# A change to a kernel

A Trainium2 kernel in raw Bass. Each change is traced through the code before it is run; then its result is given, and at the end why.

## The inputs

From the reference program:

~~~python
D_MODEL = 1024
BATCH = 1
SEQ = 1024
DEPTH = 2
DEC_BATCH = 1
DEC_SEQ = 32
PAST_LEN = 1024
CHUNK = 64
Q_BLOCK = 128
N_EVEN = (DEPTH + 1) // 2
N_ODD = DEPTH // 2
MLA_HEADS = 8
MLA_Q_LORA = 256
MLA_KV_LORA = 128
MLA_NOPE = 64
MLA_ROPE = 32
MLA_V = 64
ROPE_THETA = 10000.0
MLA_SCALE = (MLA_NOPE + MLA_ROPE) ** -0.5
SWA_HEADS = 8
SWA_KV_HEADS = 2
SWA_HD = 64
WINDOW = 128
WINDOW_CHUNKS = WINDOW // CHUNK
SWA_SCALE = SWA_HD ** -0.5
DSA_HEADS = 8
DSA_KV_HEADS = 2
DSA_HD = 128
IDX_HEADS = 8
IDX_DIM = 64
TOPK_MAX = 256
DSA_SCALE = DSA_HD ** -0.5
IDX_W_SCALE = (IDX_HEADS * IDX_DIM) ** -0.5
EVEN_IN = MLA_Q_LORA + MLA_KV_LORA + MLA_ROPE + (SWA_HEADS + 2 * SWA_KV_HEADS) * SWA_HD
EVEN_OUT = MLA_HEADS * MLA_V + SWA_HEADS * SWA_HD
ODD_IN = (DSA_HEADS + 2 * DSA_KV_HEADS) * DSA_HD + IDX_HEADS * IDX_DIM + IDX_DIM + IDX_HEADS
ODD_OUT = DSA_HEADS * DSA_HD
D_FF = 2816
CONV_W = 3
REL_BUCKETS = 32
REL_MAX_DIST = 1024
REL_HEADS = 8
LN_EPS = 1e-5
~~~

The reference program's inputs, by name, type and shape:

~~~text
x_prompt: float32 [1, 1024, 1024]
x_sample: float32 [1, 32, 1024]
cache_mla_latent: float32 [1, 1, 1024, 128]
cache_mla_kpe: float32 [1, 1, 1024, 32]
cache_swa_k: float32 [1, 1, 128, 2, 64]
cache_swa_v: float32 [1, 1, 128, 2, 64]
cache_dsa_k: float32 [1, 1, 1024, 2, 128]
cache_dsa_v: float32 [1, 1, 1024, 2, 128]
cache_dsa_idx_k: float32 [1, 1, 1024, 64]
state_ffn_conv: float32 [2, 1, 2, 5632]
c_prompt: float32 [1, 1024]
c_sample: float32 [1, 1024]
rel_bias: float32 [32, 8]
w_ada: float32 [2, 1024, 6144]
b_ada: float32 [2, 6144]
ln_mix_g: float32 [2, 1024]
ln_mix_b: float32 [2, 1024]
ln_ffn_g: float32 [2, 1024]
ln_ffn_b: float32 [2, 1024]
w_in_even: float32 [1, 1024, 1184]
g_q_lora: float32 [1, 256]
g_kv_lora: float32 [1, 128]
w_uq: float32 [1, 256, 768]
w_ukv: float32 [1, 128, 1024]
swa_sinks: float32 [1, 8]
w_out_even: float32 [1, 1024, 1024]
w_in_odd: float32 [1, 1024, 2120]
w_out_odd: float32 [1, 1024, 1024]
ffn_w_in: float32 [2, 1024, 5632]
ffn_conv_w: float32 [2, 3, 5632]
ffn_conv_b: float32 [2, 5632]
ffn_w_out: float32 [2, 2816, 1024]
~~~

## The kernel

This version passes the check below. Parts that the changes do not touch are left out, as marked.

~~~python
from contextlib import ExitStack, contextmanager
import numpy as np
import concourse.bass as bass
from concourse import mybir
F32 = mybir.dt.float32
F32R = mybir.dt.float32r
ALU = mybir.AluOpType
ACT = mybir.ActivationFunctionType
AX = mybir.AxisListType
P = 128
D = 1024
KT = D // P
TP, TS = 1024, 32
N = TP + TS
NTOK = 3
NT = N // NTOK
PAST = 1024
CHUNK = 64
NEG = -1e30
# ... lines 20 to 30 left out
NKEYS = TP + PAST + TS
# ... lines 32 to 41 left out
        self.eng, self.sem, self.n, self.extra = eng, sem, 0, 0
    def link(self, ins, standing=None):
        ins.then_inc(self.sem, 1)
        self.n += 1
        self.eng.wait_ge(self.sem, self.extra + self.n)
        if standing:
            self.eng.sem_inc(standing, 1)
    @contextmanager
    def loop(self, rounds, per, first=0):
# ... lines 51 to 60 left out
        sb = self.sb
# ... lines 62 to 73 left out
        self.ps = ctx.enter_context(nc.psum_tensor("ps", [P, 8, 512], F32))
        self.biasd = nc.dram_tensor("rel_scratch", [HEADS, P, REL_LEN], F32, kind="Internal").ap()
    def sb(self, name, shape, ctx=None, dtype=F32):
        return (ctx or self.ctx).enter_context(self.nc.sbuf_tensor("t_" + name, shape, dtype))
    def sem(self, name):
        self.held.append(self.nc.alloc_semaphore(name=name))
        return self.held[-1]
# ... lines 81 to 93 left out
def toeplitz(m, j0, width):
    return bass.AP(m.biasd.tensor, REL_BASE - TP + j0,
                   [[REL_LEN - 1, P], [P * REL_LEN, HEADS], [1, width]])
def start_stage(m):
    nc, d, ps = m.nc, m.d, m.ps
# ... lines 99 to 104 left out
        rows = m.sb("modrows", [P, 2, CW], c)
# ... lines 106 to 114 left out
        S = {n: m.sem(n) for n in names}
# ... lines 116 to 119 left out
            def _(sp):
                for u in range(NB):
                    sp.dma_start(w[:, u], d["wada"][u]).then_inc(wl[u], 16)
                with sp.Fori(1, ROUNDS) as i:
                    for u in range(NB):
                        sp.wait_ge(S["multiplied"], i * NB + (u - NB + 1))
                        sp.dma_start(w[:, u], d["wada"][bass.ds(i * NB + u, 1)]
                                     .rearrange("a p k m -> (a p) k m")).then_inc(wl[u], 16)
# ... lines 128 to 218 left out
def modulate(m, eng, layer, part, only=None):
# ... lines 220 to 227 left out
    nc, ps = m.nc, m.ps
# ... lines 229 to 235 left out
        def _(sp):
            for u in range(2):
                sp.dma_start(w[:, u], wd[u]).then_inc(wl[u], 16)
            with sp.Fori(1, KT // 2) as i:
                for u in range(2):
                    sp.wait_ge(ready, i * BANKS + (u - 1) * NTOK)
                    sp.dma_start(w[:, u], wd[bass.ds(i * 2 + u, 1)]
                                 .rearrange("a p k m -> (a p) k m")).then_inc(wl[u], 16)
        @block.tensor
        def _(pe):
            def tiles(i, first):
                for u in range(2):
                    pe.wait_ge(wl[u], i * 16 + 16)
                    for t in range(NTOK):
                        bank = u * NTOK + t
                        if not first:
                            pe.wait_ge(added, i * BANKS + (bank - BANKS + 1))
                        for k in range(kt):
                            mm = nc.tensor.matmul(ps[:, bank, 0:NT], w[:, u, k], rhs[:, k, t * NT:(t + 1) * NT],
                                                  start=k == 0, stop=k == kt - 1)
                        mm.then_inc(ready, 1)
            tiles(0, True)
            with pe.Fori(1, KT // 2) as i:
                tiles(i, False)
        @block.gpsimd
        def _(pool):
            for k in range(KT):
                nc.gpsimd.tensor_scalar(m.xT[:, k], m.xT[:, k], ALPHA, None, ALU.mult).then_inc(scaled, 1)
        @block.vector
        def _(dve):
            with dve.Fori(0, KT // 2) as i:
                for u in range(2):
                    dve.wait_ge(scaled, i * 2 + (u + 1))
                    for t in range(NTOK):
                        bank = u * NTOK + t
                        dve.wait_ge(ready, i * BANKS + (bank + 1))
                        for s, c0, cn in segments(t):
                            x = m.xT[:, bass.ds(i * 2 + u, 1), t * NT + c0:t * NT + c0 + cn] \
                                .rearrange("p a n -> p (a n)")
                            g = m.mods[:, bass.ds(i * 2 + (gate + u), 1), s:s + 1].rearrange("p a n -> p (a n)")
                            ins = nc.vector.scalar_tensor_tensor(x, ps[:, bank, c0:c0 + cn], g, x, ALU.mult, ALU.add)
                        ins.then_inc(added, 1)
def norm_stage(m, layer, part, split=None, final=False):
    nc, ps = m.nc, m.ps
    tag = f"{layer}{part}"
    names = ("centred", "squared", "summed", "mean", "inv", "root", "chain", "scaled", "shifted", "h", "stored")
    S = {n: m.sem(f"ln{tag}_{n}") for n in names}
# ... lines 283 to 285 left out
        cols = [slice(t * NT, (t + 1) * NT) for t in range(NTOK)]
        with nc.Block() as block:
            @block.tensor
            def _(pe):
                for t in range(NTOK):
                    for k in range(KT):
                        mm = nc.tensor.matmul(ps[:, t, 0:NT], m.ones[:], m.xT[:, k, cols[t]],
                                              start=k == 0, stop=k == KT - 1)
                    mm.then_inc(S["mean"], 1)
                for t in range(NTOK):
                    pe.wait_ge(S["squared"], t + 1)
                    for k in range(KT):
                        mm = nc.tensor.matmul(ps[:, NTOK + t, 0:NT], m.ones[:], m.hT[:, k, cols[t]],
                                              start=k == 0, stop=k == KT - 1)
                    mm.then_inc(S["summed"], 1)
# ... lines 301 to 347 left out
                def _(sp):
                    for k in range(KT):
                        sp.wait_ge(S["shifted"], k + 1)
                        sp.dma_start(m.d["yT"][:, k], m.xT[:, k]).then_inc(S["stored"], 16)
                    sp.wait_ge(S["stored"], 16 * KT)
def wait(eng, sem, value):
    if not isinstance(value, int) or value > 0:
        eng.wait_ge(sem, value)
def row(tile, at):
    if isinstance(at, int):
        return tile[:, at]
    return tile[:, bass.ds(at, 1)].rearrange("p a n -> p (a n)")
# ... lines 360 to 374 left out
    def slot(self, j):
        f = max(f for f in range(4) if self.starts[f] <= j)
        r = j - self.starts[f]
        return r if r else 6 * (f % 2)
    def walk(self):
        tiles = downs = 0
# ... lines 381 to 384 left out
def ffn_stage(m, layer, hh, hl, ctx):
    nc, ps, d = m.nc, m.ps, m.d
# ... lines 387 to 392 left out
    plan = FfnPlan()
# ... lines 394 to 404 left out
    S = {n: m.sem(f"ffn{layer}_{n}") for n in names}
    def rounds(eng, kind, n, body, uniform):
        count = n if kind == "up" else KT // 2
        first = 0 if uniform else 1
# ... lines 409 to 415 left out
    with nc.Block() as block:
# ... lines 417 to 511 left out
        def _(act):
            for k in range(KT):
                nc.scalar.activation(m.xT[:, k], m.xT[:, k], ACT.Copy, scale=ALPHA).then_inc(S["scaled"], 1)
            act.wait_ge(S["zeroed"], 1)
            for kind, j, n, f, tiles, downs in plan.walk():
                if kind == "down":
                    continue
                def body(r):
# ... lines 520 to 529 left out
                    wait(act, S["gated"], at)
# ... lines 531 to 538 left out
        def _(dve):
# ... lines 540 to 548 left out
            for at_item, (kind, j, n, f, tiles, downs) in enumerate(items):
# ... lines 550 to 557 left out
                def up(r):
# ... lines 559 to 562 left out
                    for tap in (1, 2):
                        for half in (1, 0):
                            ins = nc.vector.scalar_tensor_tensor(
# ... lines 566 to 573 left out
                    for s, c0 in enumerate((TP, UW - PAD)):
                        to = m.convo[:, layer, at, 4 * s:4 * s + 4] if isinstance(r, int) else \
# ... lines 576 to 583 left out
                    slot = plan.slot(j + r) if isinstance(r, int) else r + plan.slot(j + 1) - 1
# ... lines 585 to 589 left out
                    for s, (a, e) in enumerate(SEQS):
                        ins = nc.vector.tensor_tensor(pick(sl, a, e), y[:, 0, a + PAD * s:e + PAD * s],
                                                      pick(sh, a, e).bitcast(F32), ALU.subtract)
                    ins.then_inc(S["gated"], 1)
                def down(r):
                    for b in range(2):
                        following(r, b)
                        for t in range(NTOK):
                            bank = b * NTOK + t
                            dve.wait_ge(S["down_ready"], downs * (KT * NTOK) + r * UNITS + (bank + 1))
                            for s, c0, cn in segments(t):
                                cols = slice(t * NT + c0, t * NT + c0 + cn)
# ... lines 602 to 607 left out
                                ins = nc.vector.scalar_tensor_tensor(x, ps[:, bank, c0:c0 + cn], g, x, ALU.mult, ALU.add)
# ... lines 609 to 614 left out
                per = 4 if kind == "up" else 0
# ... lines 616 to 626 left out
class Keys:
    def __init__(self, q0, nq, key_tiles, sample=False, wide=False):
        self.q0, self.nq, self.tiles = q0, nq, key_tiles
        self.nk = sum(t[1] for t in key_tiles)
        self.sample, self.wide = sample, wide
# ... lines 632 to 634 left out
        self.per = 16 if wide else 4
        self.groups = -(-len(key_tiles) // self.per)
        at, self.offsets = 0, []
        for col, size, v in key_tiles:
            self.offsets.append((at, size, v))
            at += size
# ... lines 641 to 653 stand in the diff
    out = m.hT if out is None else out
# ... lines 655 to 661 stand in the diff
    with c:
        qst = m.sb(tag + "qst", [P, 2, P], c)
        prob = m.sb(tag + "prob", [P, 2, max(kb.nk for kb in blocks)], c)
        probT = m.sb(tag + "probT", [P, 2, max(len(kb.tiles) * kb.nq for kb in blocks)], c)
        if osb is None:
            osb = m.sb(tag + "osb", [P, min(2, len(blocks)), HEADS * dv], c)
# ... lines 668 to 706 stand in the diff
                slot(t, 1)
            if first < 3:
                with chain.loop(3, per, first) if chain else eng.Fori(first, 3) as t:
                    slot(t, 0)
                    slot(t, 1)
        def after(p, t, u, k):
            j = u + k
            t, u = t + j // 2, j % 2
            if isinstance(t, int) and t > 3:
                return (p["next"], t - 4, u) if p["next"] else None
            if isinstance(t, int) and t < 0:
                return (p["prev"], t + 4, u) if p["prev"] else None
            return p, t, u
        def count(p, t, u):
            return p["pair"] + t * 2 + u
        with nc.Block() as block:
# ... lines 723 to 728 stand in the diff
                    masked = not kb.sample and not sel
                    banded = kind == "swa" and not kb.sample and p["n"] > 0
                    def body(t):
                        for u in range(2):
                            n = count(p, t, u)
                            wait(pool, S["s_ready"], n - 1)
                            if bias_w:
                                wait(pool, s_free, n - 1)
                                bt = bias_of(t + 4 * u, kb)
                                to = bm[0:nq, u, 0:kb.nk]
                                standing = S["pool_turns"]
                                if sel:
                                    if u == 0 and index:
                                        pool.wait_ge(S["mask_ready"], sel.n + 1)
                                    chain.link(nc.gpsimd.tensor_tensor(to, bt, sel.score[0:nq, 0:kb.nk], ALU.add))
                                else:
                                    chain.link(nc.gpsimd.tensor_copy(to, bt), standing)
                                if masked:
                                    chain.link(nc.gpsimd.memset(bm[0:CHUNK, u, kb.nk - CHUNK:kb.nk], NEG), standing)
# ... lines 748 to 757 stand in the diff
                        with chain.loop(4, per, int(first)) if chain else pool.Fori(int(first), 4) as t:
                            body(t)
            @block.tensor
            def _(pe):
                def scores(p, t, u):
                    kb, n = p["kb"], count(p, t, u)
                    pe.wait_ge(S["q_staged"], n + 1)
                    wait(pe, s_free, n - 1)
                    s = kb.bank(ps, u)
                    for n0 in range(0, kb.nk, 512):
                        n1 = min(kb.nk, n0 + 512)
# ... lines 769 to 771 left out
                def transposes(p, t, u):
                    kb, nq = p["kb"], p["kb"].nq
                    pe.wait_ge(S["p_ready"], count(p, t, u) + 1)
                    for g in range(p["G"]):
                        wait(pe, S["t_moved"], t_group(p, t, u) + (g - len(kb.t_banks) + 1))
# ... lines 777 to 779 left out
                        mm.then_inc(S["t_ready"], 1)
                def values(p, t, u):
                    kb, nq, n = p["kb"], p["kb"].nq, count(p, t, u)
                    pe.wait_ge(S["t_moved"], t_group(p, t, u) + p["G"])
                    wait(pe, S["o_moved"], n if kb.wide else n - 1)
# ... lines 785 to 788 left out
                def outputs(p, first):
                    kb, nq = p["kb"], p["kb"].nq
                    pe.wait_ge(S["o_moved"], p["pair"] + 8)
                    for g in range(OG):
                        wait(pe, S["t_moved"], first + g - len(kb.t_banks) + 1)
                        bank = kb.t_banks[(first + g) % len(kb.t_banks)]
                        for j in range(min(4, OT - 4 * g)):
                            cols = slice((4 * g + j) * P, (4 * g + j + 1) * P)
# ... lines 797 to 826 stand in the diff
            @block.scalar
            def _(act):
                def exps(p, t, u):
                    kb, nq, n = p["kb"], p["kb"].nq, count(p, t, u)
                    act.wait_ge(S["max_ready"], n + 1)
                    wait(act, S["inv_ready"], n - 1)
                    if not bias_w:
                        prev = after(p, t, u, -2)
                        if prev:
                            wait(act, S["t_ready"], t_group(*prev) + prev[0]["G"])
                    src = prob[0:nq, u, 0:kb.nk] if bias_w else kb.bank(ps, u)
# ... lines 838 to 843 left out
                def move(p, t, u):
                    kb, nq = p["kb"], p["kb"].nq
                    for g in range(p["G"]):
                        act.wait_ge(S["t_ready"], t_group(p, t, u) + (g + 1))
                        bank = t_bank(p, t, u, g)
                        part = kb.offsets[g * kb.per:(g + 1) * kb.per]
# ... lines 850 to 854 left out
                        ins.then_inc(S["t_moved"], 1)
                def normed(p, t, u):
# ... lines 857 to 859 left out
                    cols = bass.ds((t + 4 * u) * dv, dv)
                    nc.scalar.activation(osb[0:nq, p["n"] % 2, cols], ps[0:nq, kb.o_banks[u], 0:dv], ACT.Copy,
                                         scale=stat[0:nq, u, 3:4]).then_inc(S["o_moved"], 1)
                def outputs(p, first):
                    kb, nq = p["kb"], p["kb"].nq
                    for g in range(OG):
                        act.wait_ge(S["t_ready"], first + g + 1)
                        bank = kb.t_banks[(first + g) % len(kb.t_banks)]
                        k = min(4, OT - 4 * g)
# ... lines 869 to 896 stand in the diff
                outputs(last, last["end"])
            @block.vector
            def _(dve):
                chain = Chain(dve, S["chain"])
                def maxima(p, t, u):
                    kb, nq, nk, n = p["kb"], p["kb"].nq, p["kb"].nk, count(p, t, u)
                    dve.wait_ge(S["s_ready"], n + 1)
                    s = kb.bank(ps, u)
                    wait(dve, S["p_ready"], n - 1)
                    if sink:
                        chain.link(nc.vector.tensor_copy(stat[0:nq, u, 5:6], m.sinks[0:nq, bass.ds(t + 4 * u, 1)]))
                    if bias_w:
                        prev = after(p, t, u, -2)
                        if prev:
                            wait(dve, S["t_ready"], t_group(*prev) + prev[0]["G"])
                        dve.sem_inc(S["turns"], 1)
# ... lines 913 to 923 left out
                def inverse(p, t, u):
                    nq, n = p["kb"].nq, count(p, t, u)
                    dve.wait_ge(S["p_ready"], n + 1)
                    wait(dve, S["o_moved"], n - 1)
# ... lines 928 to 931 left out
                def select(s, k):
                    sc = s.score[0:s.kb.nq, 0:s.kb.nk]
# ... lines 934 to 936 left out
                def mask(s):
                    sc = s.score[0:s.kb.nq, 0:s.kb.nk]
                    ins = nc.vector.tensor_scalar(sc, sc, TAKEN / 2, NEG, ALU.is_gt, ALU.mult)
                    if not s.kb.sample:
# ... lines 941 to 970 stand in the diff
                    per = 2 * (per + (2 * SEL_ROUNDS if p["select"] else 0))
                    slots(dve, p, lambda t, u: slot(p, t, u), chain, per)
# ... lines 973 to 980 stand in the diff
    nc, ps, d = m.nc, m.ps, m.d
    with ExitStack() as outer:
        lat = m.sb("lat", [P, NKEYS], outer)
        kpe = m.sb("kpe", [P, NKEYS], outer)
# ... lines 985 to 987 left out
        with ExitStack() as mid:
# ... lines 989 to 991 left out
            with ExitStack() as c:
# ... lines 993 to 998 left out
                S = {n: m.sem(n) for n in names}
# ... lines 1000 to 1004 left out
                with nc.Block() as block:
                    @block.sync
                    def _(sp):
                        for k in range(KT):
                            sp.dma_start(w[:, k], d["we"][:, k]).then_inc(S["we_loaded"], 16)
                        sp.wait_ge(S["e_kpe"], 1)
                        sp.wait_ge(S["e_normed"], 1)
                        sp.wait_ge(S["e_moved"], rbase)
                        outs = [(d["latT"][:, 0:TP], lat[:, 0:TP]), (d["latT"][:, TP:N], lat[:, TP + PAST:NKEYS]),
                                (d["kpeT"][:, 0:TP], kpe[R, 0:TP]), (d["kpeT"][:, TP:N], kpe[R, TP + PAST:NKEYS]),
                                (d["swakT"][:, 0:P], ks[:, TP - P:TP]),
                                (d["swakT"][:, P:2 * P], ks[:, TP + TS:SWA_COLS]),
                                (d["swav"][0], vs[:, 7]), (d["swav"][1, 0:P - TS], vs[TS:P, 8]),
                                (d["swav"][1, P - TS:P], vs[0:TS, 9])]
                        for to, src in outs:
                            sp.dma_start(to, src).then_inc(S["e_out"], 16)
                        sp.wait_ge(S["e_out"], 16 * len(outs))
                    @block.scalar
                    def _(act):
# ... lines 1024 to 1042 left out
                        for i in range(9):
                            q = vbase + i
                            act.wait_ge(S["e_ready"], q + 1)
                            rows = P if i < 8 else TS
# ... lines 1047 to 1052 left out
                        nc.scalar.activation(sq[:, 2, TP:N], lat[:, TP + PAST:NKEYS], ACT.Square).then_inc(S["e_squared"], 1)
# ... lines 1054 to 1093 left out
                    def _(dve):
                        chain = Chain(dve, S["e_chain"])
                        dve.wait_ge(S["ec_loaded"], 16 * 5)
                        for j in range(2):
                            for t in range(NTOK):
                                q = rbase + j * NTOK + t
                                dve.wait_ge(S["e_ready"], q + 1)
                                if j == 0:
                                    for s, c0, cn in segments(t):
                                        to = t * NT + c0 if s == 0 else TP + PAST
                                        src = slice(t * NT + c0, t * NT + c0 + cn)
                                        ins = nc.vector.tensor_tensor(kpe[R, to:to + cn], ps[R, q % 8, c0:c0 + cn],
                                                                      rope[R, 0, src], ALU.mult)
                                else:
                                    src = slice(t * NT, (t + 1) * NT)
                                    ins = nc.vector.tensor_tensor(rot[R, src], ps[R, q % 8, 0:NT], rope[R, 1, src], ALU.mult)
# ... lines 1110 to 1125 left out
                        for a, b, r0 in ((0, TP, 0), (TP + PAST, NKEYS, TP)):
                            ins = nc.vector.scalar_tensor_tensor(lat[:, a:b], lat[:, a:b], m.gq[:, 2:3],
                                                                 rs[:, 1, r0:r0 + b - a], ALU.mult, ALU.mult)
                        ins.then_inc(S["e_normed"], 1)
            with ExitStack() as c:
                btile = m.sb("bswa", [P, HEADS, 256], c)
                bl = m.sem("bswa_loaded")
                with nc.Block() as block:
                    @block.sync
                    def _(sp):
                        src = toeplitz(m, TP - P, 256)
                        sp.dma_start(btile[:], src).then_inc(bl, 16)
                        sp.wait_ge(bl, 16)
# ... lines 1139 to 1173 left out
def mla_up(m, part, q, kT, v, wq, wkv, cq, lat, kpe, rope, rot, R):
    nc, ps, d = m.nc, m.ps, m.d
    names = ("w_loaded", "q_ready", "q_moved", "q_rot", "chain", "k_ready", "k_moved")
    S = {n: m.sem(f"up{part}_{n}") for n in names}
    l0, nk = (0, TP) if part == 0 else (TP, N)
    chunks = [(a, min(nk, a + 512)) for a in range(0, nk, 512)]
# ... lines 1180 to 1182 left out
    with nc.Block() as block:
        @block.sync
        def _(sp):
            sp.dma_start(wkv[:], d["wukv"]).then_inc(S["w_loaded"], 16)
            if part == 0:
                sp.dma_start(wq[:], d["wuq"]).then_inc(S["w_loaded"], 16)
        @block.tensor
        def _(pe):
            pe.wait_ge(S["w_loaded"], 32 if part == 0 else 16)
            for n in range(nunits):
                h, t = divmod(n, NTOK)
                cols = slice(t * NT, (t + 1) * NT)
# ... lines 1195 to 1202 left out
            for n in range(kunits + vt):
# ... lines 1204 to 1211 left out
                else:
                    i = n - kunits
                    rows = min(P, nk - i * P)
# ... lines 1215 to 1218 left out
        def _(act):
# ... lines 1220 to 1225 left out
            for n in range(kunits + vt):
# ... lines 1227 to 1232 left out
                else:
                    i = n - kunits
                    rows = min(P, nk - i * P)
# ... lines 1236 to 1238 left out
        def _(pool):
            nc.gpsimd.tensor_copy(kT[R, :, 0:nk], spread(kpe[R, l0:l0 + nk], HEADS))
        @block.vector
        def _(dve):
            chain = Chain(dve, S["chain"])
            for n in range(nunits):
                h, t = divmod(n, NTOK)
                cols = slice(t * NT, (t + 1) * NT)
                dve.wait_ge(S["q_ready"], n + 1)
                nc.vector.tensor_tensor(rot[R, 0], ps[R, 2 * (n % 2), 0:NT], rope[R, 0, cols], ALU.mult)
                chain.link(nc.vector.tensor_tensor(rot[R, 1], ps[R, 2 * (n % 2) + 1, 0:NT], rope[R, 1, cols], ALU.mult))
                nc.vector.tensor_tensor(q[R, h, cols], rot[R, 0], rot[R, 1], ALU.add).then_inc(S["q_rot"], 1)
                dve.wait_ge(S["q_rot"], n + 1)
def odd_mixer(m):
# ... lines 1253 to 1262 stand in the diff
            wv = m.sb("wov", [P, KT, VW], c)
            names = ("ready", "moved", "v_loaded", "c_loaded", "out", "v_ready", "v_moved", "w_chain")
            S = {n: m.sem("o_" + n) for n in names}
            wl = [m.sem(f"wo_loaded{u}") for u in range(3)]
            with nc.Block() as block:
                @block.sync
                def _(sp):
                    for j in range(ODD_TILES):
                        if j >= 3:
                            sp.wait_ge(S["ready"], 3 * (j - 2))
                        sp.dma_start(w[:, j % 3], d["wo"][j]).then_inc(wl[j % 3], 16)
                        if j == 2:
# ... lines 1275 to 1283 stand in the diff
                @block.tensor
                def _(pe):
                    for j in range(ODD_TILES):
                        pe.wait_ge(wl[j % 3], 16 * (j // 3 + 1))
# ... lines 1288 to 1296 left out
                    for i in range(9):
                        if i >= 2:
                            pe.wait_ge(S["v_moved"], 2 * (i - 1))
                        rows = P if i < 8 else TS
                        for k in range(KT):
                            mm = nc.tensor.matmul(ps[0:rows, 6 + i % 2, 0:VW], m.hT[:, k, i * P:i * P + rows], wv[:, k],
                                                  start=k == 0, stop=k == KT - 1)
# ... lines 1304 to 1322 stand in the diff
                                ins = nc.scalar.activation(to, ps[:, n % 6, c0:c0 + cn], ACT.Copy,
                                                           scale=DSA_SCALE if j < 8 else 1.0)
                            ins.then_inc(S["moved"], 1)
# ... lines 1326 to 1363 stand in the diff
        hh = m.sb(f"hh{layer}", [P, KT, N], c, F32R)
        hl = m.sb(f"hl{layer}", [P, KT, N], c, F32R)
        with ExitStack() as scratch:
            m.hT = m.sb(f"h_ffn{layer}", [P, KT, N], scratch)
# ... lines 1368 to 1370 left out
def build_program(nc, dram):
    with ExitStack() as ctx:
# ... lines 1373 to 1387 left out
        stored = m.sem("conv_stored")
        with nc.Block() as block:
            @block.sync
            def _(sp):
                sp.dma_start(dram["convo"], m.convo[:]).then_inc(stored, 16)
                sp.wait_ge(stored, 16)
# ... lines 1394 to 1406 left out
    return dict(rope=rope, onehot=onehot, ident=np.eye(P, dtype=np.float32),
                ones=np.full((P, P), 1.0 / D, np.float32))
def tiles_of(w, columns):
    w = w[:, columns]
    rows, cols = w.shape
# ... lines 1412 to 1414 left out
def kernel(**inputs):
# ... lines 1416 to 1430 left out
    cols = np.concatenate([np.arange(384), np.arange(928, 1056), qs, np.arange(1056, 1184), kr, np.roll(kr, 16)])
# ... lines 1432 to 1437 left out
    cols = np.concatenate([np.arange(1280), np.arange(2048, 2112), np.arange(2048, 2112), np.arange(1536, 2048)])
# ... lines 1439 to 1456 left out
    outs = dict(yT=(P, KT, N), latT=(P, N), kpeT=(32, N), swakT=(P, 2 * P), swav=(2, P, P), dsakT=(P, 2, N),
                dsav=(P, 9, 256), idxT=(64, N), convo=(P, 2, FT, 8))
# ... lines 1459 to 1477 left out
~~~

## The check

Each version is built for the chip and then run in the instruction-level simulator with its race detector on. The run must end, and the outputs must be finite and agree with the reference within bounds. A version can fail by a data race, a semaphore race, a deadlock, NaN or inf, wrong values, a read of memory that it has not written, or a refusal by the build. The simulator fills memory that was never written with NaN and refuses most reads of bytes that still belong to an earlier tile.

## Change 1, to the kernel above

~~~diff
--- before.py
+++ after.py
@@ -641,13 +641,15 @@
     def bank(self, ps, u):
         b = self.s_bank[u]
         return ps[0:self.nq, b:b + 3 if self.wide else b + 2, :].rearrange("p a b -> p (a b)")[:, 0:self.nk]
-IDX_CHUNK = 384
+IDX_CHUNK = 512
 SEL_ROUNDS = 5
 class Selection:
     def __init__(self, n, kb, buffers, units0):
-        self.n, self.kb, self.score = n, kb, buffers[n % 2]
+        self.n, self.kb, self.score = n, kb, buffers[n % len(buffers)]
         self.units0 = units0
-        self.chunks = [(a, min(kb.nk, a + IDX_CHUNK)) for a in range(0, kb.nk, IDX_CHUNK)]
+        width = -(-kb.nk // -(-kb.nk // IDX_CHUNK))
+        self.chunks = [(a, min(kb.nk, a + width)) for a in range(0, kb.nk, width)]
+        self.C = len(self.chunks)
 def attention_stage(m, tag, blocks, kind, q_of, k_of, v_of, dv, rows, out_tile, bias_w=0, bias_of=None,
                     sink=False, index=None, sels=None, out=None, osb=None):
     nc, ps = m.nc, m.ps
@@ -655,7 +657,7 @@
     sels = sels or {}
     names = ("q_staged", "s_ready", "max_ready", "p_ready", "t_ready", "t_moved", "o_ready", "o_moved",
              "inv_ready", "chain") + ("pchain", "turns", "pool_turns") * bool(bias_w) + \
-        ("mask_ready", "relu_free") * bool(index)
+        ("mask_ready", "relu_free", "qi_staged") * bool(index)
     S = {n: m.sem(f"{tag}_{n}") for n in names}
     s_free = S["max_ready"] if bias_w else S["p_ready"]
     c = ExitStack()
@@ -668,39 +670,47 @@
         stat = m.sb(tag + "stat", [P, 2, 8], c)
         bm = m.sb(tag + "bm", [P, 2, bias_w], c) if bias_w else None
         if index:
-            relu = m.sb(tag + "relu", [P, 2, IDX_CHUNK], c)
+            relu = m.sb(tag + "relu", [P, 3, IDX_CHUNK], c)
+            qist = m.sb(tag + "qist", [P, P], c)
             best = m.sb(tag + "best", [P, 8], c)
         OT = HEADS * dv // P
         OG = -(-OT // 4)
         plan = []
         for n, kb in enumerate(blocks):
-            G = kb.groups
-            p = dict(kb=kb, n=n, pair=8 * n, G=G, prev=plan[-1] if plan else None)
-            p["T"] = (plan[-1]["end"] if plan else 0)
-            at = p["T"] + 7 * G
-            p["O_prev"] = at
-            at += OG if plan else 0
+            prev = plan[-1] if plan else None
+            p = dict(kb=kb, n=n, pair=8 * n, G=kb.groups, prev=prev, next=None)
             p["select"] = sels.get(n + 1) if index else None
             p["index"] = sels.get(n + 2) if index else None
-            p["I"] = at
-            at += 8 * len(p["index"].chunks) if p["index"] else 0
-            p["T7"] = at
-            p["end"] = at + G
-            if plan:
-                plan[-1]["next"] = p
-            p["next"] = None
+            p["C"] = p["index"].C if p["index"] else 0
+            p["T"] = prev["end"] if prev else 0
+            p["T1"] = p["T"] + p["G"] + (prev["C"] if prev else 0)
+            p["O_prev"] = p["T1"] + 6 * (p["G"] + p["C"])
+            p["T7"] = p["O_prev"] + (OG if prev else 0)
+            p["end"] = p["T7"] + p["G"] + p["C"]
+            if prev:
+                prev["next"] = p
             plan.append(p)
         last = plan[-1]
         def t_group(p, t, u):
             if isinstance(t, int) and 2 * t + u == 7:
                 return p["T7"]
-            return p["T"] + t * (2 * p["G"]) + u * p["G"]
+            if isinstance(t, int) and 2 * t + u == 0:
+                return p["T"]
+            return t * (2 * (p["G"] + p["C"])) + (p["T1"] + (u - 1) * (p["G"] + p["C"]))
+        def i_group(p, t, u):
+            if isinstance(t, int) and 2 * t + u == 7:
+                return p["next"]["T"] + p["next"]["G"]
+            if isinstance(t, int) and 2 * t + u == 6:
+                return p["T7"] + p["G"]
+            return t * (2 * (p["G"] + p["C"])) + (p["T1"] + u * (p["G"] + p["C"]) + p["G"])
+        def i_bank(p, t, u, j):
+            return 4 + (i_group(p, t if isinstance(t, int) else 0, u) + j) % 2
         def t_bank(p, t, u, g):
-            first = t_group(p, t if isinstance(t, int) else 0, u)
+            first = t_group(p, t if isinstance(t, int) else 1, u)
             return p["kb"].t_banks[(first + g) % len(p["kb"].t_banks)]
-        def slots(eng, p, slot, chain=None, per=0, peel=False):
-            first = 1 if p["n"] == 0 or peel else 0
-            if p["kb"].sample:
+        def slots(eng, p, slot, chain=None, per=0, peel=False, straight=False):
+            first = 1 if p["n"] == 0 or peel or index else 0
+            if p["kb"].sample or (straight and p["index"] and p["index"].kb.sample):
                 first = 3
             for t in range(first):
                 slot(t, 0)
@@ -723,6 +733,21 @@
             @block.gpsimd
             def _(pool):
                 chain = Chain(pool, S["pchain"]) if bias_w else None
+                def index_query(p, t, u):
+                    pool.wait_ge(S["q_staged"], count(p, t, u) + 1)
+                    at = after(p, t, u, -1)
+                    if not at or not at[0]["index"]:
+                        return
+                    p, t, u = at
+                    s = p["index"]
+                    older = after(p, t, u, -2)
+                    if older and older[0]["index"]:
+                        pool.wait_ge(S["t_ready"], i_group(*older) + older[0]["C"])
+                    pool.sem_inc(S["pool_turns"], 1)
+                    r = slice(64 * u, 64 * u + 64)
+                    nc.gpsimd.tensor_copy(qist[r, 0:s.kb.nq], row(index["q"][r], t)[:, s.kb.q0:s.kb.q0 + s.kb.nq]) \
+                        .then_inc(S["qi_staged"], 1)
+                    pool.wait_ge(S["qi_staged"], t * 2 + (8 * s.n + u + 1))
                 for p in plan:
                     kb, nq = p["kb"], p["kb"].nq
                     sel = sels.get(p["n"])
@@ -748,10 +773,12 @@
                                 if banded:
                                     chain.link(nc.gpsimd.memset(bm[CHUNK:P, u, 0:CHUNK], NEG))
                             nc.gpsimd.tensor_copy(qst[rows(u), u, 0:nq], q_of(t, u, kb)).then_inc(S["q_staged"], 1)
+                            if index:
+                                index_query(p, t, u)
                             if kind == "swa":
                                 pool.wait_ge(S["q_staged"], n + 1)
                     per = 2 * (1 + masked + banded) if bias_w else 0
-                    first = 4 if kb.sample else p["n"] == 0
+                    first = 4 if kb.sample else 2 if index else p["n"] == 0
                     for t in range(first):
                         body(t)
                     if first < 4:
@@ -797,30 +824,28 @@
                             mm = nc.tensor.transpose(ps[:, bank, j * nq:(j + 1) * nq], osb[0:nq, p["n"] % 2, cols],
                                                      m.ident[0:nq, 0:nq])
                         mm.then_inc(S["t_ready"], 1)
-                def index_scores(p, s):
-                    kb, nq, g = s.kb, s.kb.nq, p["I"]
-                    for h in range(8):
-                        r = slice(64 * (h % 2), 64 * (h % 2) + 64)
-                        for a, b in s.chunks:
-                            wait(pe, S["t_moved"], g - 1)
-                            k0 = kb.tiles[0][0]
-                            nc.tensor.matmul(ps[0:nq, 4 + g % 2, 0:b - a], index["q"][r, h // 2, kb.q0:kb.q0 + nq],
-                                             index["k"][r, k0 + a:k0 + b], start=True, stop=True).then_inc(S["t_ready"], 1)
-                            g += 1
+                def index_scores(p, t, u):
+                    s, g = p["index"], i_group(p, t, u)
+                    nq, r, k0 = s.kb.nq, slice(64 * u, 64 * u + 64), s.kb.tiles[0][0]
+                    pe.wait_ge(S["qi_staged"], t * 2 + (8 * s.n + u + 1))
+                    for j, (a, b) in enumerate(s.chunks):
+                        wait(pe, S["t_moved"], g + (j - 1))
+                        nc.tensor.matmul(ps[0:nq, i_bank(p, t, u, j), 0:b - a], qist[r, 0:nq], index["k"][r, k0 + a:k0 + b],
+                                         start=True, stop=True).then_inc(S["t_ready"], 1)
                 def slot(p, t, u):
                     for k, do in ((2, scores), (1, transposes), (0, values)):
                         at = after(p, t, u, k)
                         if at:
                             do(*at)
+                    if p["index"]:
+                        index_scores(p, t, u)
                 scores(plan[0], 0, 0)
                 scores(plan[0], 0, 1)
                 transposes(plan[0], 0, 0)
                 for p in plan:
-                    slots(pe, p, lambda t, u: slot(p, t, u))
+                    slots(pe, p, lambda t, u: slot(p, t, u), straight=True)
                     if p["prev"]:
                         outputs(p["prev"], p["O_prev"])
-                    if p["index"]:
-                        index_scores(p, p["index"])
                     slot(p, 3, 0)
                     slot(p, 3, 1)
                 outputs(last, last["end"])
@@ -869,28 +894,33 @@
                         nc.scalar.activation(out[:, out_tile + 4 * g:out_tile + 4 * g + k, kb.q0:kb.q0 + nq],
                                              ps[:, bank, 0:k * nq].rearrange("p (a n) -> p a n", a=k),
                                              ACT.Copy).then_inc(S["t_moved"], 1)
-                def index_relu(p, s):
-                    nq, g = s.kb.nq, p["I"]
-                    for n in range(8 * len(s.chunks)):
-                        a, b = s.chunks[n % len(s.chunks)]
-                        act.wait_ge(S["t_ready"], g + 1)
-                        wait(act, S["relu_free"], s.units0 + n - 1)
-                        nc.scalar.activation(relu[0:nq, n % 2, 0:b - a], ps[0:nq, 4 + g % 2, 0:b - a], ACT.Relu) \
+                def index_relu(p, t, u):
+                    at = after(p, t, u, -1)
+                    if not at or not at[0]["index"]:
+                        return
+                    p, t, u = at
+                    s, g = p["index"], i_group(p, t, u)
+                    nq = s.kb.nq
+                    for j, (a, b) in enumerate(s.chunks):
+                        act.wait_ge(S["t_ready"], g + (j + 1))
+                        first = isinstance(t, int) and t == u == 0
+                        wait(act, S["relu_free"], s.units0 if first else t * (2 * s.C) + (s.units0 + (u - 1) * s.C + j + 1))
+                        nc.scalar.activation(relu[0:nq, j, 0:b - a], ps[0:nq, i_bank(p, t, u, j), 0:b - a], ACT.Relu) \
                             .then_inc(S["t_moved"], 1)
-                        g += 1
                 def slot(p, t, u, skip_move=False):
                     for k, do in ((0, move), (1, exps), (-1, normed)):
                         at = after(p, t, u, k)
                         if at and not (skip_move and do is move):
                             do(*at)
+                            if do is move:
+                                index_relu(p, t, u)
                 exps(plan[0], 0, 0)
                 for p in plan:
                     slots(act, p, lambda t, u: slot(p, t, u), peel=True)
                     move(p, 3, 0)
+                    index_relu(p, 3, 0)
                     if p["prev"]:
                         outputs(p["prev"], p["O_prev"])
-                    if p["index"]:
-                        index_relu(p, p["index"])
                     slot(p, 3, 0, skip_move=True)
                     slot(p, 3, 1)
                 normed(last, 3, 1)
@@ -941,30 +971,43 @@
                         chain.link(ins)
                         ins = nc.vector.memset(s.score[0:CHUNK, s.kb.nk - CHUNK:s.kb.nk], NEG)
                     ins.then_inc(S["mask_ready"], 1)
-                def index_sums(p, s):
+                def index_sums(p, t, u):
+                    at = after(p, t, u, -1)
+                    if not at or not at[0]["index"]:
+                        return
+                    p, t, u = at
+                    s, g = p["index"], i_group(p, t, u)
                     kb, nq = s.kb, s.kb.nq
-                    dve.wait_ge(S["q_staged"], p["pair"] + 8)
-                    for n in range(8 * len(s.chunks)):
-                        h, (a, b) = n // len(s.chunks), s.chunks[n % len(s.chunks)]
-                        dve.wait_ge(S["t_moved"], p["I"] + n + 1)
-                        wi = index["w"][0:nq, kb.q0 // P, h:h + 1]
-                        sc, src = s.score[0:nq, a:b], relu[0:nq, n % 2, 0:b - a]
-                        if h == 0:
+                    first = isinstance(t, int) and t == u == 0
+                    if first:
+                        wait(dve, S["q_staged"], p["pair"])
+                    for j, (a, b) in enumerate(s.chunks):
+                        n = t * (2 * s.C) + (s.units0 + u * s.C + j)
+                        dve.wait_ge(S["t_moved"], g + (j + 1))
+                        wi = index["w"][0:nq, kb.q0 // P, bass.ds(t * 2 + u, 1)]
+                        sc, src = s.score[0:nq, a:b], relu[0:nq, j, 0:b - a]
+                        if first:
                             ins = nc.vector.tensor_scalar(sc, src, wi, None, ALU.mult)
                         else:
-                            dve.wait_ge(S["relu_free"], s.units0 + n + 1 - len(s.chunks))
+                            dve.wait_ge(S["relu_free"], n + (1 - s.C))
                             ins = nc.vector.scalar_tensor_tensor(sc, src, wi, sc, ALU.mult, ALU.add)
                         ins.then_inc(S["relu_free"], 1)
-                    dve.wait_ge(S["relu_free"], s.units0 + 8 * len(s.chunks))
-                    if not kb.sample:
-                        chain.link(nc.vector.memset(s.score[0:CHUNK, kb.nk - CHUNK:kb.nk], NEG))
+                    if isinstance(t, int) and 2 * t + u == 7:
+                        dve.wait_ge(S["relu_free"], s.units0 + 8 * s.C)
+                        if not kb.sample:
+                            chain.link(nc.vector.memset(s.score[0:CHUNK, kb.nk - CHUNK:kb.nk], NEG))
                 def slot(p, t, u):
                     at = after(p, t, u, 1)
                     if at:
                         maxima(*at)
                     inverse(p, t, u)
+                    start = isinstance(t, int) and t == u == 0
+                    if index and start:
+                        index_sums(p, t, u)
                     if p["select"] and not (isinstance(t, int) and t == 3):
                         select(p["select"], SEL_ROUNDS)
+                    if index and not start:
+                        index_sums(p, t, u)
                 maxima(plan[0], 0, 0)
                 for p in plan:
                     per = (1 + 2 * sink) if bias_w else int(not p["kb"].sample)
@@ -973,8 +1016,6 @@
                     if p["select"]:
                         select(p["select"], TOPK // 8 - 6 * SEL_ROUNDS)
                         mask(p["select"])
-                    if p["index"]:
-                        index_sums(p, p["index"])
                     slot(p, 3, 0)
                     slot(p, 3, 1)
 def even_mixer(m):
@@ -1253,10 +1294,10 @@
     nc, ps, d = m.nc, m.ps, m.d
     with ExitStack() as outer:
         qd = m.sb("qd", [P, HEADS, N], outer)
-        kd = m.sb("kd", [P, 2, NKEYS], outer)
+        kd = m.sb("kd", [P, 2, N], outer)
         ki = m.sb("ki", [P, NKEYS], outer)
         qi = m.sb("qi", [P, 4, N], outer)
-        v = m.sb("vd", [P, 17, 256], outer)
+        v = m.sb("vd", [P, 9, 256], outer)
         wi = m.sb("wi", [P, 9, HEADS], outer)
         with ExitStack() as c:
             w = m.sb("wo", [P, 3, KT, P], c)
@@ -1275,9 +1316,9 @@
                             sp.dma_start(wv[:], d["wov"]).then_inc(S["v_loaded"], 16)
                     sp.wait_ge(S["moved"], 3 * ODD_TILES)
                     sp.wait_ge(S["v_moved"], 18)
-                    outs = [(d["dsakT"][:, :, 0:TP], kd[:, :, 0:TP]), (d["dsakT"][:, :, TP:N], kd[:, :, TP + PAST:NKEYS]),
+                    outs = [(d["dsakT"], kd[:]),
                             (d["idxT"][:, 0:TP], ki[0:64, 0:TP]), (d["idxT"][:, TP:N], ki[0:64, TP + PAST:NKEYS]),
-                            (d["dsav"][:, 0:8], v[:, 0:8]), (d["dsav"][0:TS, 8], v[0:TS, 16])]
+                            (d["dsav"][:, 0:8], v[:, 0:8]), (d["dsav"][0:TS, 8], v[0:TS, 8])]
                     for to, src in outs:
                         sp.dma_start(to, src).then_inc(S["out"], 16)
                     sp.wait_ge(S["out"], 16 * len(outs))
@@ -1304,19 +1345,18 @@
                         mm.then_inc(S["v_ready"], 1)
                 @block.scalar
                 def _(act):
-                    for to, name in ((kd[:, :, TP:TP + PAST], "c_dsak"), (v[:, 8:16], "c_dsav"),
-                                     (ki[0:64, TP:TP + PAST], "c_idx"), (ki[64:P, TP:TP + PAST], "c_idx")):
+                    for to, name in ((ki[0:64, TP:TP + PAST], "c_idx"), (ki[64:P, TP:TP + PAST], "c_idx")):
                         act.dma_start(to, d[name]).then_inc(S["c_loaded"], 16)
                     for j in range(ODD_TILES):
                         for t in range(NTOK):
                             n = NTOK * j + t
                             act.wait_ge(S["ready"], n + 1)
                             cols = slice(t * NT, (t + 1) * NT)
-                            if j < 8 or j > 10:
-                                to = qd[:, j, cols] if j < 8 else qi[:, j - 11, cols]
+                            if j != 10:
+                                to = qd[:, j, cols] if j < 8 else kd[:, j - 8, cols] if j < 10 else qi[:, j - 11, cols]
                                 pieces = [(to, 0, NT)]
                             else:
-                                tile = kd[:, j - 8] if j < 10 else ki[:]
+                                tile = ki[:]
                                 pieces = [(tile[:, t * NT + c0:t * NT + c0 + cn] if s == 0 else tile[:, TP + PAST:NKEYS], c0, cn)
                                           for s, c0, cn in segments(t)]
                             for to, c0, cn in pieces:
@@ -1326,38 +1366,50 @@
                     for i in range(9):
                         rows = P if i < 8 else TS
                         act.wait_ge(S["v_ready"], i + 1)
-                        nc.scalar.activation(v[0:rows, i if i < 8 else 16], ps[0:rows, 6 + i % 2, 0:256], ACT.Copy) \
+                        nc.scalar.activation(v[0:rows, i], ps[0:rows, 6 + i % 2, 0:256], ACT.Copy) \
                             .then_inc(S["v_moved"], 1)
                         nc.scalar.activation(wi[0:rows, i], ps[0:rows, 6 + i % 2, 256:VW], ACT.Copy, scale=IDX_W_SCALE) \
                             .then_inc(S["v_moved"], 1)
-                    act.wait_ge(S["c_loaded"], 64)
+                    act.wait_ge(S["c_loaded"], 32)
         btile = m.hT
         prompt = [Keys(b * P, P, [(i * P, P, i) for i in range(b + 1)]) for b in range(8)]
-        sample = Keys(TP, TS, [(TP + i * P, P, 8 + i) for i in range(8)] + [(TP + PAST, TS, 16)],
+        sample = Keys(TP, TS, [(TP + i * P, P, i) for i in range(8)] + [(TP + PAST, TS, 8)],
                       sample=True, wide=True)
-        scores = [m.sb(f"score{i}", [P, N], outer) for i in range(2)]
+        scores = [m.sb(f"score{i}", [P, N], outer) for i in range(3)]
         sels, units = {}, 0
         for b, kb in enumerate(prompt + [sample]):
             if kb.nk > TOPK:
                 sels[b] = Selection(len(sels), kb, scores, units)
                 units += 8 * len(sels[b].chunks)
         for part in range(2):
-            bl = m.sem(f"bdsa_loaded{part}")
-            width, j0 = (TP, P) if part == 0 else (N, 0)
-            with nc.Block() as block:
-                @block.sync
-                def _(sp):
-                    src = toeplitz(m, j0, width)
-                    sp.dma_start(btile[:, :, 0:width], src).then_inc(bl, 16)
-                    sp.wait_ge(bl, 16)
-            attention_stage(m, f"dsa{part}", prompt if part == 0 else [sample], "dsa",
-                            lambda t, u, kb: row(qd[:], t + 4 * u)[:, kb.q0:kb.q0 + kb.nq],
-                            lambda t, u, kb, n0, n1: kd[:, u, kb.tiles[0][0] + n0:kb.tiles[0][0] + n1],
-                            lambda t, u, i, size: v[0:size, i, P * u:P * u + P],
-                            P, lambda u: slice(0, P), 0, bias_w=TP if part == 0 else N,
-                            bias_of=lambda h, kb: row(btile[0:kb.nq], h)[:, (0 if kb.sample else 7 * P - kb.q0):][:, 0:kb.nk],
-                            index=dict(q=qi, k=ki, w=wi) if part == 0 else None,
-                            sels=sels if part == 0 else {0: sels[8]}, out=qd)
+            with ExitStack() as c:
+                bl, cl = m.sem(f"bdsa_loaded{part}"), m.sem(f"dsa_cache_loaded{part}")
+                width, j0 = (TP, P) if part == 0 else (N, 0)
+                if part == 0:
+                    keys, values, at = kd, v, 0
+                else:
+                    keys, values, at = m.sb("kds", [P, 2, N], c), m.sb("vds", [P, 9, 256], c), TP
+                with nc.Block() as block:
+                    @block.sync
+                    def _(sp):
+                        sp.dma_start(btile[:, :, 0:width], toeplitz(m, j0, width)).then_inc(bl, 16)
+                        sp.wait_ge(bl, 16)
+                    if part == 1:
+                        @block.scalar
+                        def _(act):
+                            act.dma_start(keys[:, :, 0:PAST], d["c_dsak"]).then_inc(cl, 16)
+                            act.dma_start(values[:, 0:8], d["c_dsav"]).then_inc(cl, 16)
+                            nc.scalar.activation(keys[:, :, PAST:N], kd[:, :, TP:N], ACT.Copy)
+                            nc.scalar.activation(values[0:TS, 8], v[0:TS, 8], ACT.Copy)
+                            act.wait_ge(cl, 32)
+                attention_stage(m, f"dsa{part}", prompt if part == 0 else [sample], "dsa",
+                                lambda t, u, kb: row(qd[:], t + 4 * u)[:, kb.q0:kb.q0 + kb.nq],
+                                lambda t, u, kb, n0, n1: keys[:, u, kb.tiles[0][0] - at + n0:kb.tiles[0][0] - at + n1],
+                                lambda t, u, i, size: values[0:size, i, P * u:P * u + P],
+                                P, lambda u: slice(0, P), 0, bias_w=TP if part == 0 else N,
+                                bias_of=lambda h, kb: row(btile[0:kb.nq], h)[:, (0 if kb.sample else 7 * P - kb.q0):][:, 0:kb.nk],
+                                index=dict(q=qi, k=ki, w=wi) if part == 0 else None,
+                                sels=sels if part == 0 else {0: sels[8]}, out=qd)
         down_stage(m, "o", d["woo"], qd, KT, 1, 0, outer)
 def ffn_with_norms(m, layer):
     with ExitStack() as c:
~~~

### Trace

1. The diff in order.
 - `IDX_CHUNK` becomes 512. `Selection` gets even chunks, `C`, and `n % len(buffers)`.
 - New semaphore `qi_staged`. `relu` becomes [P,3,512] and `qist` [P,P] is new.
 - The plan is renumbered: `T1`, `O_prev`, `T7`, `end`, `t_group`, `i_group`, `i_bank`, `t_bank`. `slots` peels when `index` is set.
 - Pool gains `index_query`. The index work on PE, ACT and DVE moves from one lump per block to one head per slot.
 - `kd` and `v` shrink. `kds` and `vds` are loaded for part 1, there are three score buffers, and `c_loaded` is awaited at 32.

2. Chunks. Selections exist for nk above 256: 384 and 512 give C=1. 640, 768, 896 and 1024 give widths 320, 384, 448 and 512 with C=2. The sample's 1056 gives 352 and C=3. `relu` slot j is at most 2, and 512 fp32 is exactly one PSUM bank. The shapes fit.

3. Does the group numbering match PE issue order? PE slot(t,u) runs `transposes` of the next unit, then `index_scores(p, t, u)`. (0,0) of p is transposed in the previous block's slot(3,1), at T, and that block's index (3,1) follows: `next["T"] + next["G"]`. Then T1 = T+G+prev C. Slot(0,0) issues transposes (0,1) at T1 and index (0,0) at T1+G. Slot(2,1) issues transposes (3,0) at T1+5(G+C), and its index ends at T1+6(G+C)=`O_prev`. Outputs take OG groups, T7 follows, index (3,0) sits at T7+G, and `end` follows. For (1,0), `t_group` gives 2(G+C)+T1-(G+C)=T1+G+C, as issued. All agree.

4. ACT order. slot(0,0): move(0,0), relu of prev (3,1). slot(0,1): move(0,1), relu(0,0). After the loop: move(3,0), relu(2,1), outputs of prev, then slot(3,0) without move. slot(3,1): move(3,1), relu(3,0). This is the same sequence, so each `t_moved` count means the intended group.

5. Symbolic trips. PE, ACT and DVE loop t=1..2 with `index`, so (0,0) and the special 6 and 7 are always integers there. Pool starts its loop at 2: at t=2,u=0 it stages (1,1), whose older is (0,1). The general `i_group` gives T1+(G+C)+G, correct. At t=3,u=1 it stages (3,0), whose older (2,0) is general too. Bank parity is constant, since a trip adds 2(G+C). Stages without `index` have C=0, and T1+(u-1)G equals the old T+uG. `t_bank` now uses t=1, adding 2G, which a fixed bank per loop body requires to be a whole rotation anyway. The list `t_banks` itself is in left-out lines. The removed code used banks 4 + g % 2 under the same counter, with a wait of two groups back, which the new code keeps.

6. PSUM reuse. `wait(pe, S["t_moved"], g + (j - 1))` holds chunk j until group g+j-2, the last user of that bank, has been moved by ACT. PE then writes the other bank from the one being read. No collision opens.

7. Does `qist` get overwritten early? Half u is rewritten only after `pool.wait_ge(S["t_ready"], i_group(*older) + older[0]["C"])`, which counts the matmuls of the head two back. PE waits `qi_staged` at 8n+2t+u+1, one increment per head. The Trainium skill's TensorE page states that matmuls complete in program order, so the last count covers the earlier chunks. Partitions 0:64 and 64:128 match `index["k"][r]`. GpSimd touches SBUF only.

8. `relu` and score. ACT rewrites slot j after `relu_free` reaches units0+(2t+u-1)C+j+1, which is the previous head's sum over chunk j. Head 0 waits for units0, every earlier unit. DVE adds to chunk j after its own write one head back, n+1-C. Head 0 writes the chunk whole with `tensor_scalar`, so nothing unwritten is read.

9. Three buffers. In block n, Pool reads selection n-2, DVE selects n-1 and sums n: all distinct modulo 3. Buffer n%3 was last read by Pool in block n-1. `wait(dve, S["q_staged"], p["pair"])` covers all 8n stagings, each after the linked add. The smaller value replacing pair+8 is enough with three buffers.

10. Is the selection complete before `select`? Head (3,1) is summed in the next block's slot(0,0). `start` puts `index_sums` before `select`, after a wait at units0+8C and the linked NEG memset. Those are integer trips, so the chain loop's per-trip count is untouched.

11. Deadlock at the boundary. PE slot(p,3,0) needs the next block's `q_staged`, hence `mask_ready`. DVE issues that mask after its slot(2,1), whose index work needs relu(2,0), and that is already issued. PE index (3,1) needs Pool's next body (0,0), which runs after the mask. With C=2, chunk 1 waits for move(next,0,0), which needs exps on ACT and maxima on DVE slot(3,1). Neither depends on that chunk. With C=3, chunk 2 needs relu of chunk 0 in the next ACT slot, which waits on sums issued one slot earlier. No cycle closes.

12. Part 1 operands. `keys[:, :, 0:PAST]` comes by DMA, and columns PAST:N from `kd[:, :, TP:N]`, now dense in token order because j=8,9 write `kd[:, j - 8, cols]`. `vds` rows 0:8 come by DMA, and row 8 rows 0:TS from `v[0:TS, 8]`. tiles[0][0]-at = 0, and v indices run 0..8. `act.wait_ge(cl, 32)` covers both loads. The two activations carry no increment. Are they ordered with the attention? `mla_up`'s closing `nc.gpsimd.tensor_copy(kT[R, :, 0:nk]` also has none before the next stage, so the Block's end is what orders both. The Trainium skill does not describe it.

13. Space per partition. Outer loses 8192 for kd and 8192 for v and gains 4224 for scores. Part 0 adds 3072+512. Part 1 adds 8448+9216=17664, yet has smaller probT and osb and no relu. Both stay below the old part-0 peak.

14. Weighing. No fault was followed to a failure. The riskiest access is the score buffer's first rewrite while Pool may still read it, closed by `wait(dve, S["q_staged"], p["pair"])`. The remaining doubt lies in left-out bank lists and in the detector's view of the new waits. The forecast is that the version passes.

Verdict before the run: it passes the check (chance of passing: 77 in 100).

### Result

The version passed the check.

## Why change 1 passed

A near version failed with a data race:

~~~text
RaceCondition: Single-core race (core 0)
WRITE(t_dsa0relu) without proper synchronization with prior op READ(t_dsa0relu) which is DVE instruction #1463, but this WRITE is only synchronized with DVE instructions through #1461.
[cut]
~~~

From that version to this one:

~~~diff
--- before.py
+++ after.py
@@ -904,5 +904,6 @@
                     for j, (a, b) in enumerate(s.chunks):
                         act.wait_ge(S["t_ready"], g + (j + 1))
-                        wait(act, S["relu_free"], t * (2 * s.C) + (s.units0 + (u - 1) * s.C + j + 1))
+                        first = isinstance(t, int) and t == u == 0
+                        wait(act, S["relu_free"], s.units0 if first else t * (2 * s.C) + (s.units0 + (u - 1) * s.C + j + 1))
                         nc.scalar.activation(relu[0:nq, j, 0:b - a], ps[0:nq, i_bank(p, t, u, j), 0:b - a], ACT.Relu) \
                             .then_inc(S["t_moved"], 1)
~~~

The easy place to break is the first head of a selection whose chunk count is larger than that of the one before it. `relu` has one slot per chunk, and the general wait `t * (2 * s.C) + (s.units0 + (u - 1) * s.C + j + 1)` steps back by the current `s.C`, though the last reads came from a head with the earlier count.

Widths 384 and 512 give C=1, so the 640 selection has `units0` 16 and C=2. In the near version chunk 0 waits for 16-2+1=15, but unit 15 read slot 0 and frees it at 16. The sample (`units0` 80, C=3) waits for 78 and 79 where 79 and 80 are needed. Equal counts give the right value.

`s.units0 if first else` waits for every earlier unit. The message fits: a write to `t_dsa0relu` not ordered after the read in DVE #1463, synchronized only through #1461. Only this wait differs. Which of the two boundaries it caught is not named.

The rule is in the code, a count that must cover the slot's last reader. The skill's overview adds that engines synchronize only through semaphores.

On a chip. No chip run of this version is shown, and a pass in the simulator leaves that open.

The trace in hindsight. The forecast was right. Step 8 decided it: "Head 0 waits for units0, every earlier unit" is the protecting line. It did not work out why the general value fails when C goes from 1 to 2 or from 2 to 3, although step 2 had those counts, and step 14 ranked the score rewrite as riskiest instead.

No step's conclusion is found false. Step 5 leaves out one case: in the block that scores the sample, PE runs t=0..2 unrolled through `straight=True`, so it has no loop there, and the indices are integers all the same. The recounts hold: widths 320 to 512 and 352, T1+5(G+C), T1+6(G+C), and 17664 bytes.

Step 5 rested on the left-out bank lists. Step 12 inferred ordering at a Block's end from `mla_up`. The pass settles both for the checker only, along with the deadlock doubt of step 11 and whether the tiles of step 13 fit.

To carry over. When a rotating buffer has one slot per chunk and the chunk count varies between work items, let the reuse wait at the first trip of each item cover the earlier items' last reads (here every earlier unit, `units0`), not step back by the current item's count.
